# A change to a kernel

A Trainium2 kernel in raw Bass. Each change is traced through the code before it is run; then its result is given, and at the end why.

## The inputs

From the reference program:

~~~python
D_MODEL = 1024
BATCH = 1
SEQ = 512
DEPTH = 2
GRID_W = 64
CTX_LEN = 256
N_MIXERS = 4
D_FF = -(-8 * D_MODEL // (3 * 256)) * 256
DEEPNORM_ALPHA = (2 * DEPTH) ** 0.25
DEEPNORM_BETA = (8 * DEPTH) ** -0.25
LN_EPS = 1e-5
RMS_EPS = 1e-6
ROPE_BASE = 10000.0
CHUNK = 64
NEG_INF = -1e30
RET_HEADS = 4
RET_DK = D_MODEL // RET_HEADS
RET_DV = 2 * RET_DK
NA_HEADS = 16
NA_DH = D_MODEL // NA_HEADS
NA_WIN_ROWS = 8
NA_WIN_COLS = 16
NA_QBLOCK_W = 16
NA_BAND_W = NA_QBLOCK_W + NA_WIN_COLS
MLA_HEADS = 16
MLA_NOPE = 64
MLA_ROPE = 32
MLA_V = 64
MLA_Q_LORA = 512
MLA_KV_LORA = 256
MLA_QBLOCK = 128
HG_EXPAND = 128
HG_HEADS = D_MODEL // HG_EXPAND
HG_DI = D_MODEL // HG_HEADS
HG_FDIM = HG_HEADS * HG_EXPAND
DEPTH_2 = 1
HEAD_DIM = 64
SCALE = HEAD_DIM ** -0.5
NEG_INF_2 = -1e30
EPS = 1e-6
A_GROUPS = ((128, 1), (512, 4), (2048, 16))
A_HEADS_PER_GROUP = 4
A_HEADS = A_HEADS_PER_GROUP * len(A_GROUPS)
A_WIDTH = A_HEADS * HEAD_DIM
A_OUT = A_HEADS_PER_GROUP * HEAD_DIM
def setup_inputs(seed=0):
    out = dict(first_inputs(seed))
    for name, value in second_inputs(seed + 1).items():
        if name != "x":
            out[name + "_2"] = value
    return out
def setup_inputs(seed=0):
    import zlib
    import numpy as np
    out = dict(_drawn_inputs(seed))
    spreads = {}
    factors = {'ada_b': 4.115, 'na_rpb': 64.0, 'lru_ba_2': 46.386, 'lru_bx_2': 23.389}
    for name, (base, spread) in spreads.items():
        noise = np.random.default_rng([zlib.crc32(name.encode()), seed]).standard_normal(out[name].shape)
        drawn = base * np.exp(spread * noise) if base else spread * noise
        out[name] = jnp.asarray(drawn.astype(out[name].dtype))
    for name, factor in factors.items():
        out[name] = (out[name] * factor).astype(out[name].dtype)
    return out
~~~

## The kernel

This version passes the check below. Parts that the changes do not touch are left out, as marked.

~~~python
from collections import deque
from contextlib import ExitStack
import numpy as np
import concourse.bass as bass
from concourse import mybir
from concourse.alu_op_type import AluOpType as ALU
F32 = mybir.dt.float32
F32R = mybir.dt.float32r
ACT = mybir.ActivationFunctionType
AX = mybir.AxisListType.X
P = 128
D = 1024
KD = D // P
NCTX, NLAT = 256, 512
NTOK = NCTX + NLAT
CTX, LAT = 0, 1
TOKENS = {CTX: NCTX, LAT: NLAT}
START = {CTX: 0, LAT: NCTX}
BOTH, ONLY_LAT = (CTX, LAT), (LAT,)
FF = -(-8 * D // (3 * 256)) * 256
KF = FF // P
KMAX = 8
FF_CHUNKS = [(a, min(KMAX, KF - a)) for a in range(0, KF, KMAX)]
ALPHA = 4 ** 0.25
LN_EPS, RMS_EPS = 1e-5, 1e-6
NEG = -1e30
GRID = 64
ROWS = NLAT // GRID
RET_HEADS, RET_DK, RET_DV = 4, 256, 512
NA_HEADS, HEAD = 16, 64
QB, BAND, WIN = 16, 32, 16
BAND0 = [int(v) for v in np.clip(np.arange(GRID // QB) * QB - WIN // 2, 0, GRID - BAND)]
RPB_ROWS, RPB_COLS, RPB_WIDE = 15, 31, 64
REL = QB + BAND
GROUP_HEADS, DIL_GROUPS, MOBA_HEADS = 4, 3, 8
LRU_TILES = 4
ADA_REST, ADA_ALL = (2, 3, 4, 5), (0, 1, 2, 3, 4, 5)
VECS = {}
def _vec(name, n):
    VECS[name] = (sum(k for _, k in VECS.values()), n)
# ... lines 41 to 44 left out
NVEC = sum(k for _, k in VECS.values())
class Queue:
    def __init__(self, engine, sem):
        self.engine, self.sem, self.count, self.met = engine, sem, 0, {}
    def wait(self, tokens):
        for t in tokens:
            if t is None:
                continue
            if isinstance(t, list):
                self.wait(t)
                continue
            sem, value = t
            if self.met.get(id(sem), 0) < value:
                self.met[id(sem)] = value
                self.engine.wait_ge(sem, value)
    def put(self, build, *after):
        self.wait(after)
        self.count += 1
        build().then_inc(self.sem, 1)
        return self.sem, self.count
    def quiet(self, build, *after):
        self.wait(after)
        build()
    def dma(self, out, in_, slot, *after):
        self.wait(after)
        slot[1] += 16
        self.engine.dma_start(out, in_).then_inc(slot[0], 16)
        return slot[0], slot[1]
class Ring:
    def __init__(self, slots):
        self.slots, self.free, self.at = slots, [[] for _ in slots], 0
    def take(self):
        i = self.at % len(self.slots)
        assert self.free[i] is not None, "slot still in use"
        after, self.free[i] = self.free[i], None
        self.at += 1
        return i, self.slots[i], after
    def give(self, i, *tokens):
        self.free[i] = list(tokens)
class Block:
    def __init__(self, dram, key=None):
        self.dram, self.tiles, self.key = dram, dram.shape[-1] // P, key
def weight_plan(w):
    plan, trickle = [], deque()
    def start_trickle(layer, chunks):
        trickle.extend(Block(w[f"ada_{layer}"][b], (layer, b)) for c in chunks for b in range(KD * c, KD * c + KD))
    def end_trickle():
        while trickle:
            plan.append(trickle.popleft())
    def add(name, *index):
        block = w[name]
        for i in index:
            block = block[i]
        plan.append(Block(block))
        if trickle:
            plan.append(trickle.popleft())
    def ffn(name13, name2):
        for c, (f0, n) in enumerate(FF_CHUNKS):
            for f in range(f0, f0 + n):
                add(name13, f)
                add(name13, KF + f)
            for o in range(KD):
                add(f"{name2}_{c}", o)
    def ret_out(h):
        for o in range(KD):
            add("ret_out", h, o)
# ... lines 111 to 128 left out
    for pair in range(NA_HEADS // 2):
# ... lines 130 to 142 left out
    for pair in range(MOBA_HEADS // 2):
# ... lines 144 to 153 left out
def program(nc, a, w, out):
    stack = ExitStack()
    sems = []
    def sem(name):
        s = stack.enter_context(nc.semaphore(name))
        sems.append(s)
        return s
    def dma_slot(name):
        return [sem(name), 0]
    pe, act, dve, pool, sp = (Queue(engine, sem(f"done_{name}")) for name, engine in (
        ("pe", nc.tensor), ("act", nc.scalar), ("dve", nc.vector), ("pool", nc.gpsimd), ("sp", nc.sync)))
    V, S, G, T = nc.vector, nc.scalar, nc.gpsimd, nc.tensor
    class Map:
        def __init__(self, start, end):
            self.at, self.end = start, end
        def sb(self, name, shape, dt=F32):
            size = int(np.prod(shape[1:])) * mybir.dt.size(dt)
            at = (self.at + 31) // 32 * 32
            assert at + size <= self.end, f"{name}: {at + size} > {self.end}"
            self.at = at + size
            return nc.alloc_sbuf_tensor_at(name, list(shape), dt, offset=at)
    keep = Map((nc.sbuf_base + 31) // 32 * 32, nc.sbuf_usable_end)
    h_lat = keep.sb("h_lat", [P, KD, NLAT])
    x_lat = [keep.sb(f"x_lat_{s}", [P, KD, NLAT], F32R) for s in ("hi", "lo")]
    ctx_start = keep.at
    h_ctx = keep.sb("h_ctx", [P, KD, NCTX])
    x_ctx = [keep.sb(f"x_ctx_{s}", [P, KD, NCTX], F32R) for s in ("hi", "lo")]
    ctx_end = keep.at
    NRAW, NSPLIT, AHEAD = 3, 3, 2
    w_raw = keep.sb("w_raw", [P, NRAW, KMAX * P])
    w_hi = keep.sb("w_hi", [P, NSPLIT, KMAX * P], F32R)
    w_lo = keep.sb("w_lo", [P, NSPLIT, KMAX * P], F32R)
    TMPS = 2
    tmp = keep.sb("tmp", [P, TMPS, NLAT])
    total = {g: keep.sb(f"total{g}", [P, TOKENS[g]])[:, :] for g in BOTH}
# ... lines 189 to 199 left out
    banks = [stack.enter_context(nc.psum_tensor(f"bank{i}", [P, 512], F32)) for i in range(8)]
    lin = Ring(banks[0:4])
    att = Ring(banks[4:7])
    last = Ring(banks[7:8])
    def vc(name, i=0, n=1):
        c = VECS[name][0] + i
        return vec[:, c:c + n]
    def fence():
        return [(q.sem, q.count) for q in (pe, act, dve, pool) if q.count]
# ... lines 209 to 215 left out
    eps_col = {}
    for i, e in enumerate((LN_EPS, RMS_EPS)):
        eps_col[e] = small[:, i:i + 1]
        eps_set = pool.put(lambda: G.memset(eps_col[e], e))
    plan = weight_plan(w)
    h_ready = {}
    raw_sem = [dma_slot(f"loaded_w{i}") for i in range(NRAW)]
    raw_free = [[] for _ in range(NRAW)]
    raw_token, split_token, split_free = {}, {}, [[] for _ in range(NSPLIT)]
    state = {"fetched": 0, "used": 0, "split": 0, "taken": 0}
    tiles_of_split = []
    def fetch_next():
        i = state["fetched"]
        state["fetched"] += 1
        slot, block = i % NRAW, plan[i]
        if i in x_loads:
            g, dst, x = x_loads[i]
            h_ready.update({(k, g): [sp.dma(dst[:, k, :], x[:, k, :], x_sem[g])] for k in range(KD)})
        raw_token[i] = sp.dma(w_raw[:, slot, 0:block.tiles * P], block.dram, raw_sem[slot], raw_free[slot])
    def use_next():
        i = state["used"]
        state["used"] += 1
        while state["fetched"] < min(i + NRAW, len(plan)):
            fetch_next()
        raw, block = i % NRAW, plan[i]
        n = block.tiles * P
        src = w_raw[:, raw, 0:n]
        if block.key is not None and block.key[0] == "scale":
            raw_free[raw] = [first_scale_block(block.key[1], src, raw_token[i])]
            return
        if block.key is not None:
            raw_free[raw] = [modulation_block(*block.key, src, raw_token[i])]
            return
        j = state["split"]
        state["split"] += 1
        to = j % NSPLIT
        hi, lo = w_hi[:, to, 0:n], w_lo[:, to, 0:n]
        t_hi = act.put(lambda: S.activation(hi, src, ACT.Copy), raw_token[i], split_free[to])
        t_lo = dve.put(lambda: V.tensor_tensor(lo, src, hi.bitcast(F32), ALU.subtract), t_hi, split_free[to])
        raw_free[raw] = [t_lo]
        split_token[j] = t_lo
        tiles_of_split.append(block.tiles)
    def take_weights(kt):
        j = state["taken"]
        state["taken"] += 1
        while state["split"] <= j + AHEAD and state["used"] < len(plan):
            use_next()
        assert tiles_of_split[j] == kt, (j, tiles_of_split[j], kt)
        return j
    background = deque()
    def advance(works):
        while works:
            try:
                next(works[0])
                return
            except StopIteration:
                works.popleft()
    def tick(n=1):
        for _ in range(n):
            advance(background)
    def drain():
        while background:
            advance(background)
    class Split:
        def __init__(self, parts):
            self.parts, self.ready, self.read = parts, {}, []
        def ap(self, part, k, g):
            return self.parts[g][part][:, k, :]
    def linear(x, kt, groups, ticks=1):
        i = take_weights(kt)
        slot = i % NSPLIT
        taken = {g: lin.take() for g in groups}
        outs, done, steps = {}, 0, 0
        pe.wait([split_token[i]])
        for g in reversed(groups):
            index, bank, after = taken[g]
            o = bank[:, 0:TOKENS[g]]
            pe.wait([after])
            for k in range(kt):
                hi, lo = (t[:, slot, k * P:(k + 1) * P] for t in (w_hi, w_lo))
                pe.wait([x.ready[k, g]])
                pe.quiet(lambda: T.matmul(o, hi, x.ap(0, k, g), start=k == 0, stop=False))
                pe.quiet(lambda: T.matmul(o, hi, x.ap(1, k, g), start=False, stop=False))
                low = lambda: T.matmul(o, lo, x.ap(0, k, g), start=False, stop=k == kt - 1)
                if k < kt - 1:
                    pe.quiet(low)
                else:
                    token = pe.put(low)
                steps += 1
                while done < ticks * steps // (kt * len(groups)) and steps < kt * len(groups):
                    advance(background)
                    done += 1
            outs[g] = (index, o, token)
        split_free[slot] = [token]
        x.read = [token]
        tick(ticks - done)
        return [outs[g] for g in groups]
    tmp_ring = Ring([tmp[:, i, :] for i in range(TMPS)])
    def put_split(x, k, g, src, ready, cols=slice(None), view=None, src_view=None):
        hi, lo = x.ap(0, k, g), x.ap(1, k, g)
        if view is not None:
            hi, lo = view(hi), view(lo)
        t_hi = act.put(lambda: S.activation(hi, src, ACT.Copy), ready, x.read)
        t_lo = dve.put(lambda: V.tensor_tensor(lo, src, hi.bitcast(F32), ALU.subtract), t_hi, x.read)
        x.ready.setdefault((k, g), [])
        x.ready[k, g] = x.ready[k, g] + [t_lo]
        return [t_hi, t_lo]
    silu_cols = act.put(lambda: S.activation(cond_cols[:, :, :], cond_cols[:, :, :], ACT.Silu), cond_cols_loaded)
    silu_cond = act.put(lambda: S.activation(cond[:, :], cond[:, :], ACT.Silu), cond_loaded)
    mod_ready = {}
    def modulation_block(layer, b, weights, loaded):
        c = b // KD
        for g in range(2):
            t = dve.put(lambda: V.tensor_tensor_reduce(
                out=dot_out[:, :], in0=weights, in1=cond[:, g * D:(g + 1) * D], scale=1.0, scalar=0.0,
                op0=ALU.mult, op1=ALU.add, accum_out=mod[layer][:, b, g:g + 1]), loaded, silu_cond,
                state.get("dot"))
            state["dot"] = [t]
        if b % KD == KD - 1:
            finish_chunk(layer, c, mod[layer][:, KD * c:KD * c + KD, :], t)
        return t
    def finish_chunk(layer, c, src, t):
        dst = mod[layer][:, KD * c:KD * c + KD, :]
        bias = vc("ada_b", 48 * layer + KD * c, KD).unsqueeze(2).to_broadcast([P, KD, 2])
        done = dve.put(lambda: V.tensor_tensor(dst, src, bias, ALU.add), t, consts)
        if c in (1, 4):
            done = dve.put(lambda: V.tensor_scalar(dst, dst, 1.0, None, ALU.add), done)
        mod_ready[layer, c] = done
        return done
    scale_bank = {}
    def first_scale_block(b, weights, loaded):
        if b == 0:
            scale_bank["at"], scale_bank["bank"], scale_bank["free"] = att.take()
        bank = scale_bank["bank"]
        pe.wait([loaded, silu_cols, scale_bank["free"]])
        for k in range(KD):
            call = lambda: T.matmul(bank[:, 2 * b:2 * b + 2], weights[:, k * P:(k + 1) * P], cond_cols[:, k, :],
                                    start=k == 0, stop=k == KD - 1)
            if k < KD - 1:
                pe.quiet(call)
            else:
                t = pe.put(call)
        if b == KD - 1:
            att.give(scale_bank["at"], finish_chunk(0, 1, bank[:, 0:2 * KD].rearrange("p (k g) -> p k g", g=2), t))
        return t
    def need_mod(layer, c):
        while (layer, c) not in mod_ready:
            use_next()
        return mod_ready[layer, c]
    def mod_col(layer, c, k, g):
        j = 0 if g == LAT else 1
        return mod[layer][:, 8 * c + k, j:j + 1]
    PHASE, END = keep.at, keep.end // 32 * 32
    H = {CTX: h_ctx, LAT: h_lat}
    X = Split({CTX: x_ctx, LAT: x_lat})
    def to_x(k, g, src, t):
        X.ready[k, g] = []
        return put_split(X, k, g, src, t)
    def one_apart(n, begin, end):
        begun = begin(0)
        for k in range(n):
            after = begin(k + 1) if k + 1 < n else None
            end(k, begun)
            begun = after
    def modulate(layer, c, groups):
        shift, scale = need_mod(layer, c), need_mod(layer, c + 1)
        for g in groups:
            def begin(k):
                ti, t_ap, after = tmp_ring.take()
                x, h = t_ap[:, 0:TOKENS[g]], H[g][:, k, :]
                t = dve.put(lambda: V.tensor_scalar(x, h, mod_col(layer, c + 1, k, g), mod_col(layer, c, k, g),
                                                    ALU.mult, ALU.add), after, h_ready[k, g], shift, scale)
                h_ready[k, g] = [pool.put(lambda: G.tensor_scalar(h, h, ALPHA, 1.0, ALU.mult, ALU.mult), t)]
                return ti, x, t
            def end(k, begun):
                ti, x, t = begun
                tmp_ring.give(ti, *to_x(k, g, x, t))
            one_apart(KD, begin, end)
    def add_gated(layer, c, o, groups, outs, sum_up=False):
        gate_ready = need_mod(layer, c)
        for (i, bank, t), g in zip(outs, groups):
            h = H[g][:, o, :]
            t2 = dve.put(lambda: V.scalar_tensor_tensor(h, bank, mod_col(layer, c, o, g), h, ALU.mult, ALU.add),
                         t, h_ready[o, g], gate_ready)
            h_ready[o, g] = [t2]
            lin.give(i, t2)
            if sum_up and o:
                before = H[g][:, 0, :] if o == 1 else total[g]
                total_ready[g] = [pool.put(lambda: G.tensor_tensor(total[g], before, h, ALU.add), t2, total_ready[g])]
    total_ready = {g: [] for g in BOTH}
    def open_sums(g):
        i, bank, free = att.take()
        return dict(i=i, bank=bank[:, 0:TOKENS[g]], free=free, g=g)
    def add_squares(sums, k, src, ready, last_k, later=False):
        close_sums(sums)
        ti, t_ap, after = tmp_ring.take()
        sq = t_ap[:, 0:TOKENS[sums["g"]]]
        t = act.put(lambda: S.activation(sq, src, ACT.Square), ready, after)
        def product():
            sums["token"] = pe.put(lambda: T.matmul(sums["bank"], ones_mean[:, :], sq, start=k == 0, stop=k == last_k),
                                   t, sums["free"], ones_set)
            tmp_ring.give(ti, sums["token"])
        sums["pending"] = product
        if not later:
            close_sums(sums)
    def close_sums(sums):
        if sums.get("pending"):
            sums.pop("pending")()
    def rstd_rows(sums, scale, eps, rows, rows_free):
        close_sums(sums)
        t = act.put(lambda: S.activation(rows, sums["bank"], ACT.Sqrt, bias=eps, scale=scale), sums["token"], rows_free, eps_set)
        att.give(sums["i"], t)
        return dve.put(lambda: V.reciprocal(rows, rows), t)
    norm_vec_used = [[]]
    def layer_norm(which, groups, layer=None, c=None):
        gain, shift_ln = vc("ln_g", which * KD, KD), vc("ln_b", which * KD, KD)
        vec_ready = consts
        if layer is not None:
            shift, scale = need_mod(layer, c), need_mod(layer, c + 1)
            for x, src in ((4, gain), (5, shift_ln)):
                vec_ready = dve.put(lambda: V.tensor_scalar(norm_vec[:, x, :], src, ALPHA, None, ALU.mult), norm_vec_used[0])
            for g in groups:
                col = 0 if g == LAT else 1
                a_, b_ = (mod[layer][:, KD * (c + x):KD * (c + x + 1), col] for x in (1, 0))
                G_, B_ = norm_vec[:, 2 * g, :], norm_vec[:, 2 * g + 1, :]
                dve.put(lambda: V.tensor_tensor(G_, gain, a_, ALU.mult), scale, norm_vec_used[0])
                t = dve.put(lambda: V.tensor_tensor(B_, shift_ln, a_, ALU.mult), scale, norm_vec_used[0])
                vec_ready = dve.put(lambda: V.tensor_tensor(B_, B_, b_, ALU.add), t, shift)
        stats = {}
        for g in reversed(groups):
            n = TOKENS[g]
            i, bank, free = att.take()
            t = pe.put(lambda: T.matmul(bank[:, 0:n], ones_mean[:, :], total[g], start=True, stop=True),
                       free, ones_set, total_ready[g])
            stats[g] = sums = open_sums(g)
            for k in range(KD):
                h = H[g][:, k, :]
                t_c = dve.put(lambda: V.tensor_tensor(h, h, bank[:, 0:n], ALU.subtract), t, h_ready[k, g])
                add_squares(sums, k, h, t_c, KD - 1)
            att.give(i, t_c)
            sums["mean_read"] = t
        for g in reversed(groups):
            n, sums, rows = TOKENS[g], stats[g], total[g]
            t_rows = rstd_rows(sums, 1.0, eps_col[LN_EPS], rows, sums["mean_read"])
            def begin(k):
                h = H[g][:, k, :]
                t_n = dve.put(lambda: V.tensor_tensor(h, h, rows, ALU.mult), t_rows)
                total_ready[g] = [t_n]
                if layer is None:
                    h_ready[k, g] = [pool.put(lambda: G.tensor_scalar(h, h, gain[:, k:k + 1], shift_ln[:, k:k + 1],
                                                                      ALU.mult, ALU.add), t_n)]
                    return
                ti, t_ap, after = tmp_ring.take()
                x = t_ap[:, 0:n]
                t_x = act.put(lambda: S.activation(x, h, ACT.Identity, bias=norm_vec[:, 2 * g + 1, k:k + 1],
                                                   scale=norm_vec[:, 2 * g, k:k + 1]), t_n, after, vec_ready)
                h_ready[k, g] = [pool.put(lambda: G.tensor_scalar(h, h, norm_vec[:, 4, k:k + 1], norm_vec[:, 5, k:k + 1],
                                                                  ALU.mult, ALU.add), t_x, vec_ready)]
                norm_vec_used[0] = [t_x, h_ready[k, g]]
                return ti, x, t_x
            def end(k, begun):
                if begun:
                    ti, x, t_x = begun
                    tmp_ring.give(ti, *to_x(k, g, x, t_x))
            one_apart(KD, begin, end)
    def rms_norm(sums, gain, finish):
        rows = total[LAT]
        t_rows = rstd_rows(sums, 1.0, eps_col[RMS_EPS], rows, total_ready[LAT])
        def begin(k):
            ti, t_ap, free = tmp_ring.take()
            x = t_ap[:, 0:NLAT]
            t = dve.put(lambda: V.scalar_tensor_tensor(x, H[LAT][:, k, :], vc(gain, k), rows, ALU.mult, ALU.mult),
                        t_rows, free, h_ready[k, LAT])
            total_ready[LAT] = [t]
            return ti, x, t
        def end(k, begun):
            ti, x, t = begun
            tmp_ring.give(ti, *finish(k, x, t))
        one_apart(KD, begin, end)
    def ffn(name, groups, prev, add):
        m = Map(PHASE, END)
        hid = Split({g: [m.sb(f"{name}_hid{g}{s}", [P, KMAX, TOKENS[g]], F32R) for s in ("hi", "lo")] for g in groups})
        silu = Ring([m.sb(f"{name}_silu{i}", [P, NTOK]) for i in range(2)])
        hid.read = prev
        silu.free = [prev, prev]
        for f0, nf in FF_CHUNKS:
            for j in range(nf):
                si, s_ap, free = silu.take()
                t_silu = {}
                for (i, bank, t), g in zip(linear(X, KD, groups), groups):
                    cols = slice(START[g], START[g] + TOKENS[g])
                    t_silu[g] = act.put(lambda bank=bank, cols=cols, s_ap=s_ap: S.activation(s_ap[:, cols], bank, ACT.Silu), t, free)
                    lin.give(i, t_silu[g])
                ended = []
                for (i, bank, t), g in zip(linear(X, KD, groups), groups):
                    cols = slice(START[g], START[g] + TOKENS[g])
                    t2 = dve.put(lambda bank=bank, cols=cols, s_ap=s_ap: V.tensor_tensor(s_ap[:, cols], bank, s_ap[:, cols], ALU.mult), t, t_silu[g])
                    lin.give(i, t2)
                    hid.ready[j, g] = []
                    ended += put_split(hid, j, g, s_ap[:, cols], t2)
                silu.give(si, *ended)
            for o in range(KD):
                add(o, linear(hid, nf, groups), f0 + nf == KF)
    m = Map(PHASE, END)
    ret_q = m.sb("ret_q", [P, 2, NTOK])
    ret_k = m.sb("ret_k", [P, 2, NTOK])
    ret_vt = m.sb("ret_vt", [P, NTOK])
    ret_v = m.sb("ret_v", [P, NTOK // P, RET_DV])
    y_hi = {g: m.sb(f"ret_y_hi{g}", [P, 4, TOKENS[g]], F32R) for g in BOTH}
    y_at = m.at
    y_lo = {g: m.sb(f"ret_y_lo{g}", [P, 4, TOKENS[g]], F32R) for g in BOTH}
    over = Map(y_at, m.at)
    gate = {g: over.sb(f"ret_gate{g}", [P, 4, TOKENS[g]]) for g in BOTH}
    scores = m.sb("ret_scores", [P, NTOK // P, NLAT])
    scores_ctx = m.sb("ret_scores_ctx", [P, NCTX // P, NCTX])
    WIDE = NLAT + 3 * P
# ... lines 532 to 536 left out
    rope_sem = dma_slot("loaded_rope")
    for dst, src in zip(rope, (a["cos"], a["sin"])):
        rope_loaded = pool.dma(dst[:, :], src, rope_sem)
    dist_sem = dma_slot("loaded_dist")
# ... lines 541 to 546 left out
    near_ready, near_used = [None], [None]
    def decay_tables(h):
        near_ready[0] = []
        half = WIDE // 2
        for c0 in (0, half):
            i0, d_ap, f0 = tmp_ring.take()
            i1, e_ap, f1 = tmp_ring.take()
            d, e1, e2 = d_ap[:, 0:half], e_ap[:, 0:half], near[:, c0:c0 + half]
            t0 = pool.dma(d, w["dist"][:, c0:c0 + half], dist_sem, f0)
            yield
            t = dve.put(lambda: V.tensor_scalar(e1, d, 0.0, None, ALU.max), t0, f1)
            t = act.put(lambda: S.activation(e1, e1, ACT.Exp, scale=log_gamma[:, h:h + 1]), t, lg_ready)
            t_f = pool.put(lambda: G.affine_select(out=e1, in_=e1, compare_op=ALU.is_ge, fill=0.0,
                                                   base=c0 - 3 * P, pattern=[[1, half]], channel_multiplier=-1), t)
            t = dve.put(lambda: V.tensor_scalar(e2, d, 0.0, None, ALU.min), t0, near_used[0])
            t = act.put(lambda: S.activation(e2, e2, ACT.Exp, scale=neg_lg[:, 4 + h:5 + h]), t, lg_ready)
            t_b = pool.put(lambda: G.affine_select(out=e2, in_=e2, compare_op=ALU.is_ge, fill=0.0,
                                                   base=3 * P - c0, pattern=[[-1, half]], channel_multiplier=1), t)
            n = min(half, NLAT + P - c0)
            fo = far[:, c0:c0 + n]
            t_fo = act.put(lambda: S.activation(fo, d[:, 0:n], ACT.Exp, bias=far_bias[:, h:h + 1],
                                                scale=log_gamma[:, h:h + 1]), t0, lg_ready, near_used[0])
            yield
            t_n = dve.put(lambda: V.tensor_tensor(e2, e2, e1, ALU.add), t_f, t_b)
            t_e = act.put(lambda: S.activation(e1[:, 0:n], d[:, 0:n], ACT.Exp, bias=far_bias[:, 4 + h:5 + h],
                                               scale=neg_lg[:, 4 + h:5 + h]), t_n)
            yield
            t_far = dve.put(lambda: V.tensor_tensor(fo, fo, e1[:, 0:n], ALU.add), t_fo, t_e)
            near_ready[0] += [t_n, t_far]
            tmp_ring.give(i0, t_e)
            tmp_ring.give(i1, t_far)
    for _ in decay_tables(0):
        pass
    need_mod(0, 0), need_mod(0, 1)
    for g in (LAT, CTX):
        use_next()
        modulate(0, 0, (g,))
    ret = {"q": {}, "k": {}, "v": [], "gate": {}, "s_read": [], "qk_read": [], "v_read": [], "y_read": [],
           "s_ready": {}, "vt_read": [], "sq_read": []}
    Y = Split({g: [y_hi[g], y_lo[g]] for g in BOTH})
    def ret_project_qk(h):
        for name, dst in (("q", ret_q), ("k", ret_k)):
            for half in range(2):
                outs = linear(X, KD, BOTH, 5)
                i, bank, t = outs[0]
                ret[name][half, CTX] = [act.put(lambda bank=bank, half=half, dst=dst: S.activation(
                    dst[:, half, 0:NCTX], bank, ACT.Copy), t, ret["qk_read"])]
                lin.give(i, *ret[name][half, CTX])
                i, bank, t = outs[1]
                lat = slice(NCTX, NTOK)
                if half == 0:
                    t1 = act.put(lambda bank=bank, dst=dst: S.activation(dst[:, 0, lat], bank, ACT.Copy), t, ret["qk_read"])
                    lin.give(i, t1)
                    continue
                i0, t_ap, free = tmp_ring.take()
                i1, u_ap, free1 = tmp_ring.take()
                x1, x2, p1, p2 = dst[:, 0, lat], dst[:, 1, lat], t_ap[:, 0:NLAT], u_ap[:, 0:NLAT]
                ta = dve.put(lambda bank=bank, p1=p1: V.tensor_tensor(p1, bank, rope[1][:, :], ALU.mult), t, free, rope_loaded)
                tb = dve.put(lambda bank=bank, x2=x2: V.tensor_tensor(x2, bank, rope[0][:, :], ALU.mult), t, ret["qk_read"])
                lin.give(i, tb)
                tc = pool.put(lambda x1=x1, p2=p2: G.tensor_tensor(p2, x1, rope[1][:, :], ALU.mult), t1, free1, rope_loaded)
                td = pool.put(lambda x1=x1: G.tensor_tensor(x1, x1, rope[0][:, :], ALU.mult), tc)
                te = dve.put(lambda x2=x2, p2=p2: V.tensor_tensor(x2, x2, p2, ALU.add), tb, tc)
                tf = dve.put(lambda x1=x1, p1=p1: V.tensor_tensor(x1, x1, p1, ALU.subtract), td, ta)
                tmp_ring.give(i0, tf)
                tmp_ring.give(i1, te)
                ret[name][0, LAT], ret[name][1, LAT] = [tf], [te]
    def ret_v_tiles(j, ts):
        ret["vt_read"] = []
        for s0, ns in ((2, 4), (0, 2)):
            i, bank, free = att.take()
            for s in range(ns):
                cols = slice((s0 + s) * P, (s0 + s + 1) * P)
                t = pe.put(lambda: T.transpose(bank[:, s * P:(s + 1) * P], ret_vt[:, cols], ident[:, :]), ts, free, consts)
            t2 = dve.put(lambda: V.tensor_copy(
                ret_v[:, s0:s0 + ns, j * P:(j + 1) * P], bank[:, 0:ns * P].rearrange("p (s c) -> p s c", c=P)), t, ret["v_read"])
# ... lines 623 to 668 left out
    def ret_readout():
        for g in (LAT, CTX):
# ... lines 671 to 702 left out
            yield
    def ret_out(sum_up=False):
        for o in range(KD):
            add_gated(0, 2, o, BOTH, linear(Y, 4, BOTH), sum_up)
        ret["y_read"] = Y.read
# ... lines 708 to 794 left out
    na_y = Split({LAT: [m.sb(f"na_y_{s}", [P, KD, NLAT], F32R) for s in ("hi", "lo")]})
# ... lines 796 to 806 left out
    na_y.read = prev
# ... lines 808 to 811 left out
    rpb_dram = nc.dram_tensor("rpb_padded", [NA_HEADS * RPB_ROWS, RPB_WIDE], F32)
    half_rows = NA_HEADS * RPB_ROWS // 2
    pad = tmp[0:half_rows, 0, 0:2 * RPB_WIDE].rearrange("p (a c) -> p a c", a=2)
    ti, _, free = tmp_ring.take()
    if ti != 0:
        tmp_ring.give(ti, *free)
        ti, _, free = tmp_ring.take()
# ... lines 819 to 823 left out
    rpb_copies = nc.dram_tensor("rpb_copies", [QB, rpb_size], F32)
    copy_sem = dma_slot("copied_rpb")
    rpb_stored = pool.dma(rpb_copies.ap(), bass.AP(rpb_dram.ap().tensor, 0, [[0, QB], [1, rpb_size]]), copy_sem, rpb_stored)
    BAND_START = [BAND0[n] - QB * n + QB for n in range(4)]
    VARIANT = [0, 1, 1, 2]
    grid = lambda ap: ap.rearrange("p (r c) -> p r c", c=GRID)
    vt_read = [prev]
    def na_head_bias(head):
        ri, rel, rfree = na_rel.take()
        for r in range(ROWS):
            src = bass.AP(rpb_copies.ap().tensor, (head * RPB_ROWS + 7 - r) * RPB_WIDE + 15,
                          [[rpb_size - 1, QB], [RPB_WIDE, ROWS], [1, REL]])
            t = pool.dma(rel[r * QB:(r + 1) * QB, :, :], src, rel_sem[ri], rfree, rpb_stored)
        bi, bias, bfree = na_bias.take()
        ts = []
        for v, n in enumerate((0, 1, 3)):
            b0 = BAND_START[n]
            ts.append(pool.put(lambda v=v, b0=b0: G.tensor_tensor(
                bias[:, v, :].rearrange("p (r c) -> p r c", c=BAND), rel[:, :, b0:b0 + BAND],
                na_mask[:, v:v + 1, :].to_broadcast([P, ROWS, BAND]), ALU.add), t, bfree, mask_loaded))
        na_rel.give(ri, *ts)
        return bi, bias, ts
    plain = lambda ap: ap
    def na_pair(pair):
        qi, q, qfree = na_q.take()
        (i, bank, t), = linear(X, KD, ONLY_LAT, 4)
        tq = act.put(lambda: S.activation(q[:, :].rearrange("p (n r c) -> p r n c", r=ROWS, c=QB),
                                          bank.rearrange("p (r n c) -> p r n c", r=ROWS, c=QB),
                                          ACT.Copy, scale=HEAD ** -0.5), t, qfree)
        lin.give(i, tq)
        ki, kk, kfree = na_k.take()
        tk = []
        for (i, bank, t), g in zip(linear(X, KD, BOTH, 4), BOTH):
            tk.append(act.put(lambda bank=bank, g=g: S.activation(kk[:, START[g]:START[g] + TOKENS[g]], bank, ACT.Copy), t, kfree))
            lin.give(i, tk[-1])
        vi, vv, vfree = na_v.take()
        tv = []
        for (i, bank, t), g in zip(linear(X, KD, BOTH, 4), BOTH):
            dst = na_vt[:, START[g]:START[g] + TOKENS[g]]
            if g == LAT:
                dst, bank = dst.rearrange("p (c r) -> p r c", r=ROWS), grid(bank)
            tv.append(act.put(lambda: S.activation(dst, bank, ACT.Copy), t, vt_read[0]))
            lin.give(i, tv[-1])
        tiles = [na_vt[:, s * P:(s + 1) * P] for s in range(2)]
        for n in range(4):
            for u in range(2):
                c0 = NCTX + ROWS * (BAND0[n] + QB * u)
                tiles.append(na_vt[:, c0:c0 + P])
        v_ready = []
        for c0 in range(0, 10, 4):
            nt = min(4, 10 - c0)
            i, bank, free = att.take()
            for c in range(nt):
                t = pe.put(lambda c=c, c0=c0, bank=bank: T.transpose(bank[:, c * P:(c + 1) * P], tiles[c0 + c], ident[:, :]), tv, free)
            t2 = dve.put(lambda c0=c0, nt=nt, bank=bank: V.tensor_copy(vv[:, c0:c0 + nt, :], bank[:, 0:nt * P].rearrange("p (s c) -> p s c", c=P)), t, vfree)
            att.give(i, t2)
            v_ready.append(t2)
        vt_read[0] = [t]
        jobs = []
        drain()
        biases = [na_head_bias(2 * pair + e) for e in range(2)]
        for n in range(4):
            for e in range(2):
                rows = slice(64 * e, 64 * e + 64)
                bi, bias, b_ready = biases[e]
                lhsT = q[rows, n * P:(n + 1) * P]
                keys = grid(kk[rows, NCTX:NTOK])[:, :, BAND0[n]:BAND0[n] + BAND]
                def bias_read(ts, n=n, bi=bi):
                    if n == 3:
                        na_bias.give(bi, *ts)
                def finish(bank, t, n=n):
                    view = lambda ap: grid(ap)[:, :, QB * n:QB * n + QB]
                    return put_split(na_y, pair, LAT, bank.rearrange("p (r c) -> p r c", c=QB), t, view=view)
                def done(t, n=n):
                    if n == 3:
                        na_q.give(qi, t)
                        na_k.give(ki, t)
                        na_v.give(vi, t)
# ... lines 902 to 909 left out
    for pair in range(NA_HEADS // 2):
# ... lines 911 to 917 left out
    PATTERNS = (("w", 0, 4, 1024), ("d4", 4, 4, 256), ("d16", 8, 4, 256), ("c", 12, 8, 640))
# ... lines 919 to 921 left out
    def relative_bias():
        table_loaded = pool.dma(table[:, :], a["table"], table_sem)
        for name, h0, nh, width in PATTERNS:
            by_distance = nc.dram_tensor(f"toeplitz_{name}", [nh, width], F32)
            for c0 in range(0, width, NLAT):
# ... lines 927 to 938 left out
                tmp_ring.give(pi, t)
                pool.wait([stored])
                tmp_ring.give(qi, stored)
                yield
            copies = nc.dram_tensor(f"toeplitz_copies_{name}", [P, nh * width], F32)
# ... lines 944 to 951 left out
    sums = open_sums(LAT)
# ... lines 953 to 957 left out
    o_a = Split({LAT: [m.sb(f"o_a_{s}", [P, 2, NLAT], F32R) for s in ("hi", "lo")]})
    o_b = Split({LAT: [m.sb(f"o_b_{s}", [P, 4, NLAT], F32R) for s in ("hi", "lo")]})
    o_c = Split({LAT: [m.sb(f"o_c_{s}", [P, 4, NLAT], F32R) for s in ("hi", "lo")]})
    for x in (o_a, o_b, o_c):
        x.read = prev
    merge_start = m.at
    DIL_KEYS = NLAT + 2 * P
# ... lines 965 to 978 left out
    def diagonals(name, head, width, base, step, cols):
        copies, pitch = toep[name]
        return bass.AP(copies.ap().tensor, head * width + base, [[pitch + step, P], [1, cols]])
    bias_sem = [dma_slot(f"loaded_dil_bias{i}") for i in range(2)]
    def dil_head_bias(j):
        bi, bias, free = dil_bias.take()
        pool.dma(bias[:, 0:U0W], diagonals("w", j, 1024, 508, -4, U0W), bias_sem[bi], free, toep["copied"])
        pool.dma(bias[:, U0W:U0W + P], diagonals("d4", j, 256, 127, -1, P), bias_sem[bi])
        t = pool.dma(bias[:, U0W + P:U0W + 2 * P], diagonals("d16", j, 256, 127, -1, P), bias_sem[bi])
        return bi, bias, [t]
    dil = {"read": [prev], "vt": [prev]}
    by4 = lambda ap: ap.rearrange("p (i r) -> p r i", r=4)
    def v_tiles(dst, sources, ready, free_v):
        ts = []
        for c0 in range(0, len(sources), 4):
            nt = min(4, len(sources) - c0)
            i, bank, free = att.take()
            for c in range(nt):
                t = pe.put(lambda c=c, c0=c0, bank=bank: T.transpose(bank[:, c * P:(c + 1) * P], sources[c0 + c], ident[:, :]), ready, free)
            t2 = dve.put(lambda c0=c0, nt=nt, bank=bank: V.tensor_copy(dst(c0, nt), bank[:, 0:nt * P].rearrange("p (s c) -> p s c", c=P)), t, free_v)
            att.give(i, t2)
            ts.append(t2)
        return ts, t
    def dilated_pair(jp):
        ready = []
# ... lines 1004 to 1015 left out
            ts, t = v_tiles(lambda c0, nt, g=g: dil_v[:, 4 * g + c0:4 * g + c0 + nt, :], src, tv, dil["read"])
# ... lines 1017 to 1021 left out
        for r in range(4):
            for e in range(2):
                rows = slice(64 * e, 64 * e + 64)
                bi, bias, b_ready = biases[e]
                def bias_read(ts, r=r, bi=bi):
                    if r == 3:
                        dil_bias.give(bi, *ts)
                def finish(bank, t, r=r):
                    return put_split(o_a, jp, LAT, bank, t, view=lambda ap: by4(ap)[:, r, :])
                def done(t, r=r):
                    if r == 3:
                        dil["read"] = [t]
# ... lines 1034 to 1043 left out
    for which, name in enumerate(("lru_wa", "lru_wx")):
# ... lines 1045 to 1067 left out
        (i, bank, t), = linear(X, KD, ONLY_LAT, 4)
# ... lines 1069 to 1081 left out
        for which, (dst, b) in enumerate(((r, "lru_ba"), (ig, "lru_bx"))):
# ... lines 1083 to 1119 left out
    mb_sem = [dma_slot(f"loaded_moba_bias{i}") for i in range(2)]
    def moba_pair(pair):
        (i, bank, t), = linear(X, KD, ONLY_LAT, 4)
        qi, q, free = mq.take()
# ... lines 1124 to 1141 left out
        for n in range(4):
            for e in range(2):
                rows = slice(64 * e, 64 * e + 64)
                bi, bias, b_ready = biases[e]
                def bias_read(ts, n=n, bi=bi):
                    if n == 3:
                        mb.give(bi, *ts)
                def finish(bank, t, n=n):
                    return put_split(o_c, pair, LAT, bank, t, view=lambda ap: ap[:, n * P:(n + 1) * P])
                def done(t, n=n):
                    if n == 3:
                        mq.give(qi, t)
                        mk.give(ki, t)
                        mv.give(vi, t)
# ... lines 1156 to 1161 left out
    for pair in range(MOBA_HEADS // 2):
# ... lines 1163 to 1166 left out
    merged = Split({LAT: [m.sb(f"merged_{s}", [P, KD, NLAT], F32R) for s in ("hi", "lo")]})
    merged.read = prev
# ... lines 1169 to 1173 left out
    for o in range(KD):
        si, mixed, sfree = sum_r.take()
        t_sum = None
        for branch, (x, kt) in enumerate(((o_a, 2), (o_b, 4), (o_c, 4))):
# ... lines 1178 to 1189 left out
        sum_r.give(si, *put_split(merged, o, LAT, mixed[:, :], t_sum))
    def add_plain(o, outs, sums):
        (i, bank, t), = outs
        h = H[LAT][:, o, :]
        t2 = dve.put(lambda: V.tensor_tensor(h, bank, h, ALU.add), t, h_ready[o, LAT])
        h_ready[o, LAT] = [t2]
        lin.give(i, t2)
        if sums:
            add_squares(sums, o, h, t2, KD - 1, later=True)
    sums = open_sums(LAT)
# ... lines 1200 to 1203 left out
    sums = open_sums(LAT)
    ffn("ffn2", ONLY_LAT, prev, lambda o, outs, end: add_plain(o, outs, sums if end else None))
    out_sem = dma_slot("stored_out")
    def store(k, ap, t):
        end = sp.dma(out[:, k, :], ap, out_sem, t)
        sp.wait([end])
        return [end]
    rms_norm(sums, "g_final", store)
    assert state["used"] == len(plan) and state["taken"] == state["split"]
    stack.close()
def _blocks(m):
    K, N = m.shape
    return np.ascontiguousarray(m.reshape(K // P, P, N // P, P).transpose(2, 1, 0, 3)).reshape(N // P, P, K)
def _cols(v):
    return np.ascontiguousarray(v.reshape(-1, P).T)
def _buckets(dist):
    d = np.maximum(dist, 0)
    df = np.maximum(d, 1).astype(np.float32)
    large = 16 + (np.log(df / np.float32(16)) / np.float32(np.log(2048 / 16)) * np.float32(16)).astype(np.int32)
    return np.where(d < 16, d, np.minimum(large, 31))
def _one_hot(dist, valid, width):
    hot = np.zeros((33, width), np.float32)
    row = np.where(valid, _buckets(dist), 32)
    hot[row, np.arange(len(dist))] = 1.0
    hot[32, len(dist):] = 1.0
    return hot
# ... lines 1230 to 1255 left out
def kernel(**inputs):
# ... lines 1257 to 1267 left out
        for c, (f0, k) in enumerate(FF_CHUNKS):
# ... lines 1269 to 1287 left out
    for which, group in enumerate((acts, wts)):
        for name, array in group.items():
            arrays[f"in_{name}"] = array
            aps[which][name] = nc.dram_tensor(f"in_{name}", list(array.shape), mybir.dt.from_np(array.dtype),
                                              kind="ExternalInput").ap()
    out = nc.dram_tensor("out_t", [P, KD, NLAT], F32, kind="ExternalOutput")
# ... lines 1294 to 1297 left out
~~~

## The check

Each version is built for the chip and then run in the instruction-level simulator with its race detector on. The run must end, and the outputs must be finite and agree with the reference within bounds. A version can fail by a data race, a semaphore race, a deadlock, NaN or inf, wrong values, a read of memory that it has not written, or a refusal by the build. The simulator fills memory that was never written with NaN and refuses most reads of bytes that still belong to an earlier tile. The race detector takes semaphore waits and drains, with what follows from them, as order. Queue order serves between TensorE's matmuls and transposes, except in the row-tile case below; on another engine it does not order a compute instruction's write after an earlier compute instruction's read, whatever the distance. It also counts as data races, when nothing orders them, two engines on one PSUM bank and 32-partition quadrant, reads included; two matmuls from different row tiles of one tiling mode into one bank and quadrant; and two Pool instructions in which different Q7 cores both read or both write the same 16 partitions, the cores being counted from each operand's start partition. A wait on an engine's compute instruction covers its earlier compute instructions. Most reads of SBUF or PSUM bytes last written under another tensor's name are refused, padding included.

## Change 1, to the kernel above

~~~diff
--- before.py
+++ after.py
@@ -255,10 +255,10 @@
         raw_free[raw] = [t_lo]
         split_token[j] = t_lo
         tiles_of_split.append(block.tiles)
-    def take_weights(kt):
+    def take_weights(kt, ahead=AHEAD):
         j = state["taken"]
         state["taken"] += 1
-        while state["split"] <= j + AHEAD and state["used"] < len(plan):
+        while state["split"] <= j + ahead and state["used"] < len(plan):
             use_next()
         assert tiles_of_split[j] == kt, (j, tiles_of_split[j], kt)
         return j
@@ -281,35 +281,43 @@
             self.parts, self.ready, self.read = parts, {}, []
         def ap(self, part, k, g):
             return self.parts[g][part][:, k, :]
+    def multiply(x, kt, i, g, ticks):
+        slot = i % NSPLIT
+        index, bank, after = lin.take()
+        o = bank[:, 0:TOKENS[g]]
+        pe.wait([split_token[i], after])
+        done = 0
+        for k in range(kt):
+            hi, lo = (t[:, slot, k * P:(k + 1) * P] for t in (w_hi, w_lo))
+            pe.wait([x.ready[k, g]])
+            pe.quiet(lambda: T.matmul(o, hi, x.ap(0, k, g), start=k == 0, stop=False))
+            pe.quiet(lambda: T.matmul(o, hi, x.ap(1, k, g), start=False, stop=False))
+            low = lambda: T.matmul(o, lo, x.ap(0, k, g), start=False, stop=k == kt - 1)
+            if k < kt - 1:
+                pe.quiet(low)
+            else:
+                token = pe.put(low)
+            while done < ticks * (k + 1) // kt:
+                advance(background)
+                done += 1
+        split_free[slot] = [token]
+        x.read = [token]
+        return index, o, token
     def linear(x, kt, groups, ticks=1):
         i = take_weights(kt)
-        slot = i % NSPLIT
-        taken = {g: lin.take() for g in groups}
-        outs, done, steps = {}, 0, 0
-        pe.wait([split_token[i]])
-        for g in reversed(groups):
-            index, bank, after = taken[g]
-            o = bank[:, 0:TOKENS[g]]
-            pe.wait([after])
-            for k in range(kt):
-                hi, lo = (t[:, slot, k * P:(k + 1) * P] for t in (w_hi, w_lo))
-                pe.wait([x.ready[k, g]])
-                pe.quiet(lambda: T.matmul(o, hi, x.ap(0, k, g), start=k == 0, stop=False))
-                pe.quiet(lambda: T.matmul(o, hi, x.ap(1, k, g), start=False, stop=False))
-                low = lambda: T.matmul(o, lo, x.ap(0, k, g), start=False, stop=k == kt - 1)
-                if k < kt - 1:
-                    pe.quiet(low)
-                else:
-                    token = pe.put(low)
-                steps += 1
-                while done < ticks * steps // (kt * len(groups)) and steps < kt * len(groups):
-                    advance(background)
-                    done += 1
-            outs[g] = (index, o, token)
-        split_free[slot] = [token]
-        x.read = [token]
-        tick(ticks - done)
+        outs, left = {}, ticks
+        for n, g in enumerate(reversed(groups)):
+            share = left if n == len(groups) - 1 else ticks * 2 // 3
+            left -= share
+            outs[g] = multiply(x, kt, i, g, share)
         return [outs[g] for g in groups]
+    def linear_pair(x, kt, context_late, ticks=1):
+        if not context_late:
+            return linear(x, kt, BOTH, ticks), linear(x, kt, BOTH, ticks)
+        blocks = [take_weights(kt), take_weights(kt, AHEAD - 1)]
+        lat = [multiply(x, kt, i, LAT, 6) for i in blocks]
+        drain()
+        return [[multiply(x, kt, i, CTX, 0), o] for i, o in zip(blocks, lat)]
     tmp_ring = Ring([tmp[:, i, :] for i in range(TMPS)])
     def put_split(x, k, g, src, ready, cols=slice(None), view=None, src_view=None):
         hi, lo = x.ap(0, k, g), x.ap(1, k, g)
@@ -377,20 +385,24 @@
             after = begin(k + 1) if k + 1 < n else None
             end(k, begun)
             begun = after
-    def modulate(layer, c, groups):
+            if k % 2:
+                yield
+    def at_once(pieces):
+        for _ in pieces:
+            pass
+    def modulate(layer, c, g):
         shift, scale = need_mod(layer, c), need_mod(layer, c + 1)
-        for g in groups:
-            def begin(k):
-                ti, t_ap, after = tmp_ring.take()
-                x, h = t_ap[:, 0:TOKENS[g]], H[g][:, k, :]
-                t = dve.put(lambda: V.tensor_scalar(x, h, mod_col(layer, c + 1, k, g), mod_col(layer, c, k, g),
-                                                    ALU.mult, ALU.add), after, h_ready[k, g], shift, scale)
-                h_ready[k, g] = [pool.put(lambda: G.tensor_scalar(h, h, ALPHA, 1.0, ALU.mult, ALU.mult), t)]
-                return ti, x, t
-            def end(k, begun):
-                ti, x, t = begun
-                tmp_ring.give(ti, *to_x(k, g, x, t))
-            one_apart(KD, begin, end)
+        def begin(k):
+            ti, t_ap, after = tmp_ring.take()
+            x, h = t_ap[:, 0:TOKENS[g]], H[g][:, k, :]
+            t = dve.put(lambda: V.tensor_scalar(x, h, mod_col(layer, c + 1, k, g), mod_col(layer, c, k, g),
+                                                ALU.mult, ALU.add), after, h_ready[k, g], shift, scale)
+            h_ready[k, g] = [pool.put(lambda: G.tensor_scalar(h, h, ALPHA, 1.0, ALU.mult, ALU.mult), t)]
+            return ti, x, t
+        def end(k, begun):
+            ti, x, t = begun
+            tmp_ring.give(ti, *to_x(k, g, x, t))
+        yield from one_apart(KD, begin, end)
     def add_gated(layer, c, o, groups, outs, sum_up=False):
         gate_ready = need_mod(layer, c)
         for (i, bank, t), g in zip(outs, groups):
@@ -441,22 +453,21 @@
                 dve.put(lambda: V.tensor_tensor(G_, gain, a_, ALU.mult), scale, norm_vec_used[0])
                 t = dve.put(lambda: V.tensor_tensor(B_, shift_ln, a_, ALU.mult), scale, norm_vec_used[0])
                 vec_ready = dve.put(lambda: V.tensor_tensor(B_, B_, b_, ALU.add), t, shift)
-        stats = {}
-        for g in reversed(groups):
-            n = TOKENS[g]
+        def normalise(g):
+            n, rows = TOKENS[g], total[g]
             i, bank, free = att.take()
             t = pe.put(lambda: T.matmul(bank[:, 0:n], ones_mean[:, :], total[g], start=True, stop=True),
                        free, ones_set, total_ready[g])
-            stats[g] = sums = open_sums(g)
+            sums = open_sums(g)
             for k in range(KD):
                 h = H[g][:, k, :]
                 t_c = dve.put(lambda: V.tensor_tensor(h, h, bank[:, 0:n], ALU.subtract), t, h_ready[k, g])
                 add_squares(sums, k, h, t_c, KD - 1)
+                if k % 2:
+                    yield
             att.give(i, t_c)
-            sums["mean_read"] = t
-        for g in reversed(groups):
-            n, sums, rows = TOKENS[g], stats[g], total[g]
-            t_rows = rstd_rows(sums, 1.0, eps_col[LN_EPS], rows, sums["mean_read"])
+            t_rows = rstd_rows(sums, 1.0, eps_col[LN_EPS], rows, t)
+            yield
             def begin(k):
                 h = H[g][:, k, :]
                 t_n = dve.put(lambda: V.tensor_tensor(h, h, rows, ALU.mult), t_rows)
@@ -477,7 +488,10 @@
                 if begun:
                     ti, x, t_x = begun
                     tmp_ring.give(ti, *to_x(k, g, x, t_x))
-            one_apart(KD, begin, end)
+            yield from one_apart(KD, begin, end)
+        at_once(normalise(LAT))
+        if CTX in groups:
+            background.append(normalise(CTX))
     def rms_norm(sums, gain, finish):
         rows = total[LAT]
         t_rows = rstd_rows(sums, 1.0, eps_col[RMS_EPS], rows, total_ready[LAT])
@@ -491,7 +505,7 @@
         def end(k, begun):
             ti, x, t = begun
             tmp_ring.give(ti, *finish(k, x, t))
-        one_apart(KD, begin, end)
+        at_once(one_apart(KD, begin, end))
     def ffn(name, groups, prev, add):
         m = Map(PHASE, END)
         hid = Split({g: [m.sb(f"{name}_hid{g}{s}", [P, KMAX, TOKENS[g]], F32R) for s in ("hi", "lo")] for g in groups})
@@ -502,12 +516,14 @@
             for j in range(nf):
                 si, s_ap, free = silu.take()
                 t_silu = {}
-                for (i, bank, t), g in zip(linear(X, KD, groups), groups):
+                late = f0 + j == 0 and CTX in groups
+                products = linear_pair(X, KD, True) if late else (linear(X, KD, groups), None)
+                for (i, bank, t), g in zip(products[0], groups):
                     cols = slice(START[g], START[g] + TOKENS[g])
                     t_silu[g] = act.put(lambda bank=bank, cols=cols, s_ap=s_ap: S.activation(s_ap[:, cols], bank, ACT.Silu), t, free)
                     lin.give(i, t_silu[g])
                 ended = []
-                for (i, bank, t), g in zip(linear(X, KD, groups), groups):
+                for (i, bank, t), g in zip(products[1] or linear(X, KD, groups), groups):
                     cols = slice(START[g], START[g] + TOKENS[g])
                     t2 = dve.put(lambda bank=bank, cols=cols, s_ap=s_ap: V.tensor_tensor(s_ap[:, cols], bank, s_ap[:, cols], ALU.mult), t, t_silu[g])
                     lin.give(i, t2)
@@ -575,19 +591,19 @@
             near_ready[0] += [t_n, t_far]
             tmp_ring.give(i0, t_e)
             tmp_ring.give(i1, t_far)
-    for _ in decay_tables(0):
-        pass
+    at_once(decay_tables(0))
     need_mod(0, 0), need_mod(0, 1)
-    for g in (LAT, CTX):
-        use_next()
-        modulate(0, 0, (g,))
+    use_next()
+    at_once(modulate(0, 0, LAT))
+    background.append(modulate(0, 0, CTX))
     ret = {"q": {}, "k": {}, "v": [], "gate": {}, "s_read": [], "qk_read": [], "v_read": [], "y_read": [],
            "s_ready": {}, "vt_read": [], "sq_read": []}
     Y = Split({g: [y_hi[g], y_lo[g]] for g in BOTH})
     def ret_project_qk(h):
         for name, dst in (("q", ret_q), ("k", ret_k)):
+            pair = linear_pair(X, KD, h == 0 and name == "q", 5)
             for half in range(2):
-                outs = linear(X, KD, BOTH, 5)
+                outs = pair[half]
                 i, bank, t = outs[0]
                 ret[name][half, CTX] = [act.put(lambda bank=bank, half=half, dst=dst: S.activation(
                     dst[:, half, 0:NCTX], bank, ACT.Copy), t, ret["qk_read"])]
@@ -853,12 +869,13 @@
         lin.give(i, tq)
         ki, kk, kfree = na_k.take()
         tk = []
-        for (i, bank, t), g in zip(linear(X, KD, BOTH, 4), BOTH):
+        k_outs, v_outs = linear_pair(X, KD, pair == 0, 4)
+        for (i, bank, t), g in zip(k_outs, BOTH):
             tk.append(act.put(lambda bank=bank, g=g: S.activation(kk[:, START[g]:START[g] + TOKENS[g]], bank, ACT.Copy), t, kfree))
             lin.give(i, tk[-1])
         vi, vv, vfree = na_v.take()
         tv = []
-        for (i, bank, t), g in zip(linear(X, KD, BOTH, 4), BOTH):
+        for (i, bank, t), g in zip(v_outs, BOTH):
             dst = na_vt[:, START[g]:START[g] + TOKENS[g]]
             if g == LAT:
                 dst, bank = dst.rearrange("p (c r) -> p r c", r=ROWS), grid(bank)
~~~

### Trace

**Step 1, the hunks in order.**
- `take_weights` gains `ahead`, default `AHEAD` = 2. Touches `w_hi`/`w_lo` slots.
- `linear` becomes calls of `multiply`, one per group. Each takes its own `lin` bank and sets `split_free` and `x.read`.
- `linear_pair` is new: both latent products of two blocks, `drain()`, both context products.
- `one_apart` becomes a generator and `at_once` exhausts one. `modulate` is a generator for one group.
- `layer_norm`: per-group generator `normalise`. LAT runs at once, CTX goes to `background`.
- `rms_norm` wraps `one_apart` in `at_once`.
- `ffn`: its first pair uses `linear_pair` when CTX is present.
- Startup: one `use_next()` instead of two, with CTX modulation in the background.
- `ret_project_qk` and `na_pair` use `linear_pair`.

**Step 2, weight slots in the late pair.** Can a split overwrite block j while its context product is pending? Take j = 0. `while state["split"] <= j + ahead` runs until split = 3, so blocks 0, 1, 2 sit in slots 0, 1, 2. The second call has j = 1 and ahead = 1: 3 <= 2 is false, so nothing is split. A full `AHEAD` would have put block 3 into slot 0. The next take, j = 2, needs split = 5: blocks 3 and 4 go to slots 0 and 1. Both are governed by `split_free[slot] = [token]`, last set by the context products. A middle pair starting at j repeats this with j+3 and j+4. `normalise` calls no `use_next`. `modulate` calls `need_mod(0, 0)` and `need_mod(0, 1)`, both already in `mod_ready`. Slots hold.

**Step 3, ordinary `linear` and early `split_free`.** After the LAT product the slot is marked free although CTX still reads it. A split in between would need `use_next`, and `take_weights` ran before either product. The CTX product then stores the later token. No printed background routine splits weights.

**Step 4, ticks after the last matmul.** The old guard `steps < kt * len(groups)` is gone, so at k = 7 `advance` runs before `x.read = [token]`. Can it write what the product reads? During a late LAT product the background writes only `x_ctx` of X, while the product reads `x_lat`. The stale `X.read` names the previous product, on PE, which follows every earlier context read. When the background is drained, `X.read` is the second latent token, which is stricter. Attention work writes `na_y`, not X.

**Step 5, is the context X new when read?** `drain()` stands before `multiply(x, kt, i, CTX, 0)`. `to_x` has by then reset `X.ready[k, CTX]` and filled it with `t_lo`, and `t_lo` waited for `t_hi`. `pe.wait([x.ready[k, g]])` therefore covers hi and lo. In `na_pair` the product before the pair is `ONLY_LAT`. In `ffn` the pair is the first product. For retention `h == 0 and name == "q"` is the first in this routine; the call order against `ret_project_vg` is not printed.

**Step 6, startup loads.** `h_ready[k, CTX]` is filled by `fetch_next` through `x_loads`, and one `use_next` was removed. The LAT modulation still follows the same first `use_next`. The CTX generator first runs in a tick, after `take_weights` has brought split to 3. Fetching is at least as far as the removed call would bring it unless blocks were already split ahead, which would itself mean further fetching. The `x_loads` indices are left out.

**Step 7, `lin` banks.** The late pair takes LAT0, LAT1, CTX0, CTX1: all four slots, each once. In `na_pair` the q bank is given before. `[[multiply(CTX), o] ...]` returns (CTX, LAT), the order of `BOTH`. The ordinary pair also holds four banks by its end, where the old code held two. Would the next take assert? In `ret_project_qk` both halves give CTX and LAT before the next name, and `na_pair` gives all in its two loops. A background job that took `lin` during the second product could meet a held slot. The printed transposes and sums use `att`, but `attend`, `stage_scores` and `ret_readout` are left out, so this stays unproved.

**Step 8, `att` and `tmp` across yields.** `normalise` holds a mean bank and a sums bank, two of three, while yielding. LAT gives both back first: it takes i and i+1, CTX takes i+2 and i. Between ticks of `normalise` the foreground takes neither `att` nor `tmp`. `one_apart` leaves one `tmp` slot held at a yield. The next foreground `tmp_ring.take`, in `ret_project_qk`, comes after `drain()`. While the CTX `modulate` or `normalise` is `works[0]`, `advance` finishes it before another starts, so two generators do not mix slots. The `pad` code takes tmp slot 0; a generator merely appended has taken nothing.

**Step 9, orders inside `normalise`.** The mean matmul waits `total_ready[g]`, hence the Pool sums that read h. `t_c` waits for that matmul and `h_ready`. Sqrt writes `rows` after `sums["token"]` and after `t`, the mean matmul that read `total`. The multiply of h waits `t_rows`, which follows the last square through PE. `norm_vec` columns are 0/1 for CTX and 2/3 for LAT. `vec_ready` is the last DVE write and covers the earlier ones. `norm_vec_used` ends with the CTX readers, later on ACT and Pool than the LAT ones. `begin` and `end` bind g as a parameter.

**Step 10, PSUM and PE order.** Square matmuls now fall between the matmuls of an open latent group. The Trainium skill's PSUM page makes `first_mm` clear only its own bank and quadrants. The sums use `att` banks 4–6 and the products `lin` banks 0–3, so no group loses its bits. ACT and DVE read a product bank after its `token`, and reuse waits `after`.

**Step 11, deadlock.** Every wait names a token already issued when the wait is emitted, PE waits inside generators included. The emission order is thus a valid execution order, and no cycle can form.

**Step 12, caller details.** In `ffn`, `products[1] or linear(...)` runs the second product after the silu when not late, and uses the finished list when late. In `ret_project_qk`, evacuation takes `ret["qk_read"]` after both products, so ticked readers are included. `na_v.take()` now comes after the v product and sees at least as many gives.

**Step 13, forecast.** No fault follows from the printed lines. The riskiest new access is the late context product reading weight slots j and j+1 after other work. It is closed by `take_weights(kt, AHEAD - 1)`, with `drain()` closing its X operand. What remains is a hidden background user of `lin`. The version is expected to pass.

Verdict before the run: it passes the check (chance of passing: 85 in 100).

### Result

The version passed the check.

## Why change 1 passed

A near version failed with a data race:

~~~text
RaceCondition: Single-core race (core 0)
WRITE(w_hi_56) without proper synchronization with prior op READ(w_hi_56) which is PE instruction #66, but this WRITE is only synchronized with PE instructions through #64.
Prior Instruction I-444 :  PE Matmult out=[dt.float32@bank0_set:[[512, 128], [1, 512]]] in=[dt.float32r@x_lat_lo_51_set:[[4096, 128], [1, 512]], dt.float32r@w_hi_56_set:[[3072, 128], [1, 128]]] start_tensor_calc=False stop_tensor_calc=False tile_size=(128, 128) tile_position=(0, 0) 
[cut]
~~~

From that version to this one:

~~~diff
--- before.py
+++ after.py
@@ -256,8 +256,8 @@
         split_token[j] = t_lo
         tiles_of_split.append(block.tiles)
-    def take_weights(kt):
+    def take_weights(kt, ahead=AHEAD):
         j = state["taken"]
         state["taken"] += 1
-        while state["split"] <= j + AHEAD and state["used"] < len(plan):
+        while state["split"] <= j + ahead and state["used"] < len(plan):
             use_next()
         assert tiles_of_split[j] == kt, (j, tiles_of_split[j], kt)
@@ -315,5 +315,5 @@
         if not context_late:
             return linear(x, kt, BOTH, ticks), linear(x, kt, BOTH, ticks)
-        blocks = [take_weights(kt), take_weights(kt)]
+        blocks = [take_weights(kt), take_weights(kt, AHEAD - 1)]
         lat = [multiply(x, kt, i, LAT, 6) for i in blocks]
         drain()
~~~

The likeliest break is a late pair holding two weight blocks unread while the ring has only `NSPLIT` = 3 slots. For the first pair, `take_weights(kt)` at j = 0 loops while split <= 2, so blocks 0, 1 and 2 fill slots 0, 1 and 2. `take_weights(kt, AHEAD - 1)` at j = 1 tests 3 <= 2 and splits nothing. Block 3 is split only at the next take (j = 2), after `multiply` has put the context product's token in `split_free[0]`.

The near version's second call uses the full `AHEAD`: 3 <= 3 holds, so block 3 is split into slot 0 before block 0's product is issued. `split_free[0]` is still empty, so the activation writing `w_hi` cannot wait for that product.

The message fits: PE #66 reads `w_hi_56` and `x_lat_lo` into bank0. The write is ordered only through #64, likely the last of the 8 x 8 = 64 matmuls of the scale blocks, known through `raw_free`; #66 is then the second matmul of block 0's latent product. That the unordered write is block 3's is likely, as the message does not name it.

The deciding rule comes from the code: a token list can only order a reader issued before the list is read. The message confirms the missing order.

On a chip. No chip run of this version is shown, and a pass in the simulator leaves that open.

The trace in hindsight. The forecast was right. Step 2 decided it: it ran both takes with real counts and stated that "A full `AHEAD` would have put block 3 into slot 0", which is the near version's fault. Step 5 rested partly on the unprinted call order against `ret_project_vg`, step 6 on the left-out `x_loads` indices, and step 7 on left-out attention and readout lines. The pass settles these doubts for the checked run: no held `lin` slot was taken, the context loads were in place and no context operand was read too early. Step 11's argument, that every wait names an already issued token, agrees with a run that ended.

To carry over. When a change takes several blocks from a prefetched ring before issuing their readers, recount how far each take refills: the refill must not reach a slot whose reader has not yet stored its token.
